# A change to a kernel

A Trainium2 kernel in raw Bass. Each change is traced through the code before it is run; then its result is given, and at the end why.

## The inputs

From the reference program:

~~~python
D_MODEL = 1024
BATCH = 1
SEQ = 256
DEPTH = 2
D_FF = 2816
NORM_EPS = 1e-6
LRU_WIDTH = 512
LRU_HEADS = 8
LRU_HEAD_DIM = LRU_WIDTH // LRU_HEADS
LRU_CONV_WIDTH = 4
LRU_C = 8.0
MLA_HEADS = 8
QK_NOPE_DIM = 64
QK_ROPE_DIM = 32
V_HEAD_DIM = 64
Q_LORA_RANK = 384
KV_LORA_RANK = 256
ROPE_THETA = 10000.0
Q_BLOCK = 128
CONV_CH = 512
CONV_WIDTH = 31
N_BRANCH = 3
IN_A = 2 * LRU_WIDTH
IN_B = Q_LORA_RANK + KV_LORA_RANK + QK_ROPE_DIM
IN_C = 2 * CONV_CH
IN_G = N_BRANCH * D_MODEL
D_IN = IN_A + IN_B + IN_C + IN_G
MAX_POS_OFFSET = 4096
HEAD_DIM = 64
FOX_HEADS = 4
NSA_HEADS = 8
NSA_KV_GROUPS = 2
DIL_HEADS = 4
MIX_WIDTH = (FOX_HEADS + NSA_HEADS + DIL_HEADS) * HEAD_DIM
DIL_PATTERNS = ((128, 1), (512, 4), (2048, 16))
ROPE_THETA_2 = 500000.0
ROPE_DIM = HEAD_DIM // 4
CMP_BLOCK = 32
CMP_STRIDE = 16
CMP_HIDDEN = 4 * HEAD_DIM
SEL_BLOCK = 64
SEL_TOPK = 16
NSA_WINDOW = 512
CONV_WIDTH_2 = 3
RMS_EPS = 1e-6
NEG_INF = -1e30
FORCE_SCORE = 1e9
N_IN = sum(IN_SPLITS)
def setup_inputs(seed=0):
    out = dict(first_inputs(seed))
    for name, value in second_inputs(seed + 1).items():
        if name != "x":
            out[name + "_2"] = value
    return out
def setup_inputs(seed=0):
    import zlib
    import numpy as np
    out = dict(_drawn_inputs(seed))
    spreads = {}
    factors = {'ffn1_norm': 3.328,
     'lru_b_gate': 32.303,
     'q_norm': 8.0,
     'kv_norm': 5.043,
     'conv_ln_g': 2.842,
     'ffn2_norm': 3.959,
     'b_nsa_gate_2': 8.0,
     'cmp_pos_k_2': 4.987,
     'conv_b_2': 4.937,
     'conv_ln_b': 5.925,
     'conv_b_out': 3.657}
    for name, (base, spread) in spreads.items():
        noise = np.random.default_rng([zlib.crc32(name.encode()), seed]).standard_normal(out[name].shape)
        drawn = base * np.exp(spread * noise) if base else spread * noise
        out[name] = __import__('jax').numpy.asarray(drawn.astype(out[name].dtype))
    for name, factor in factors.items():
        out[name] = (out[name] * factor).astype(out[name].dtype)
    return out
~~~

## The kernel

This version passes the check below. Parts that the changes do not touch are left out, as marked.

~~~python
import concourse.bass as bass
from concourse import mybir
from contextlib import ExitStack
import numpy as np
F32 = mybir.dt.float32
F32R = mybir.dt.float32r
I32 = mybir.dt.int32
ACT = mybir.ActivationFunctionType
ALU = mybir.AluOpType
AX = mybir.AxisListType
T = 256
P = 128
D = 1024
KT = D // P
# ... lines 15 to 33 left out
UNIT_ORDER1 = ([("pa", i) for i in range(4)]
# ... lines 35 to 37 left out
               + [("O", i) for i in range(5)])
UNIT_BLOCKS1 = dict(pa=16, pb=16, lr=8, pc=16, uq=12, uk=16, A=12, B=12, C=12, O=16)
MIX1_UNITS = [8 if u in (("O", 3), ("O", 4)) else UNIT_BLOCKS1[u[0]] for u in UNIT_ORDER1]
UNITS1 = FFN_UNITS + MIX1_UNITS + FFN_UNITS
PARTED1 = [dict(lr=0, uq=0, uk=0, A=8, B=8, C=8).get(u[0], n) for u, n in zip(UNIT_ORDER1, MIX1_UNITS)]
# ... lines 43 to 60 left out
def first_steps():
# ... lines 62 to 66 left out
    for u in range(8):
        s.append(("A", u))
        if u and u % 2 == 0:
            s.append(("V", u // 2 - 1))
# ... lines 71 to 73 left out
    s.append(("V", 3))
# ... lines 75 to 85 left out
    return s + [("O", i) for i in range(5)]
# ... lines 87 to 91 left out
FREER = dict(pb="a", pc="v", pa="a", stat_lat="a", uq="v", uk="a", uv="a", lr="a", li="a", S="v", T="a", V="a",
             A="v", C="a", B="v", O="v", stat_mu="v", stat_ln="a", stat="a", up="v", down="v") | {("pa", 0): "v", ("pa", 1): "v"}
FIXED_BANK = dict(stat_lat=7, stat_mu=7, stat_ln=7, stat=7, T=6, V=7)
class Groups:
    def __init__(self, steps, freer=FREER, fixed=FIXED_BANK):
        self.mark, self.bank, self.freer = {}, {}, {}
        marks = 0
# ... lines 99 to 105 stand in the diff
                self.mark[g] = marks
                continue
            if kind.startswith("up"):
# ... lines 109 to 114 left out
            elif kind == "cmp":
# ... lines 116 to 126 left out
            self.before[g] = last.get(bank)
            if who is None:
                continue
# ... lines 130 to 132 left out
        self.marks, self.last = marks, last
class Signal:
    def __init__(self, sem, per, ahead=0):
        self.sem, self.per, self.ahead = sem, per, ahead
    def __call__(self, layer, n):
        return self.sem, layer * self.per + (self.ahead * self.per + n)
def layer_steps1():
    ffn = lambda w: [(f"up{w}", j) for j in range(FT)] + [(f"down{w}", t) for t in range(KT)]
    return [("stat", 0)] + ffn(0) + [("stat", 1)] + STEPS1 + [("stat", 2)] + ffn(1)
def used_marks1(mark):
    out = [mark["up0", j] for j in range(FT)]
    out += [mark["down0", t] - 1 + half for t in range(KT) for half in range(2)]
    last = {("lr", 0): ("li", 1), ("uq", 0): ("uq", 1), ("uq", 2): ("uq", 3), ("uk", 0): ("uv", 1)}
    out += [mark[last.get(u, u)] for u in UNIT_ORDER1]
# ... lines 147 to 150 left out
FOX_HEADS, NSA_HEADS, DIL_HEADS, HD = 4, 8, 4, 64
GROUPS = 2
ATTN_SCALE = HD ** -0.5
CMP_BLOCK, CMP_STRIDE = 32, 16
N_CMP = (T - CMP_BLOCK) // CMP_STRIDE + 1
SLOT = 16
# ... lines 157 to 160 left out
KC, VC, NQ, KS, KW, FQ, FK, DQ, DK, FGATE = 0, 1, 2, 6, 7, 8, 10, 12, 14, 16
F_TILES = [(2 * i, 2 * i + 1) for i in range(8)] + [(16,)]
ROTATED = {0: (KC,), 1: (2, 3), 2: (4, 5), 3: (KS, KW), 6: (12, 13), 7: (14, 15)}
PAIRS2 = [(kind, i) for i in range(4) for kind in ("sel", "win")] + [("fox", 0), ("fox", 1), ("dil", 0), ("dil", 1)]
NPAIR = len(PAIRS2)
NSA_LAST = 8
LAST_OF_TILE = {m for m in range(NSA_LAST) if m % 2} | set(range(NSA_LAST, NPAIR))
O2_TILE = dict(fox=0, sel=2, win=2, dil=6)
# ... lines 169 to 186 stand in the diff
    s = MIX2_FIRST + [("SS", 0)]
    for m in range(NPAIR + 1):
# ... lines 189 to 196 stand in the diff
    s = list(MIX2_FIRST)
# ... lines 198 to 233 stand in the diff
UNIT_BLOCKS2 = dict(f=16, va=16, vb=4 * VB_COLS // P, ca=16, cmp=16, O=16)
UNITS2 = [8 if u == ("f", 8) else UNIT_BLOCKS2[u[0]] for u in UNIT_ORDER2] + FFN_UNITS
FFN2_AT = len(UNIT_ORDER2)
UNIT_OF2 = {u: n for n, u in enumerate(UNIT_ORDER2)}
def layer_steps2():
    return (STEPS2[:2] + [("stat", 0)] + STEPS2[2:] + [("stat", 1)] + [("up0", j) for j in range(2)] + [("stat", 2)] + [("up0", j) for j in range(2, FT)]
            + [("down0", t) for t in range(KT)] + [("stat", 3)])
def used_marks2(mark):
    both = {("va", 0): ("va", 1), ("vb", 0): ("vb", 1)}
    out = [mark[both.get(u, u)] for u in UNIT_ORDER2]
# ... lines 244 to 247 left out
CONST2, NCONST2 = columns([("perm", P), ("dil", 384), ("pick", FOX_HEADS * P), ("cmp_bias", 2 * SLOT), ("cmp_keep", 2 * SLOT),
# ... lines 249 to 254 left out
def build(nc, io):
    with ExitStack() as ctx:
# ... lines 257 to 320 left out
        with ExitStack() as phase:
# ... lines 322 to 326 left out
            h1 = sbuf("h1", [P, 4, 2 * SLOT], F32, phase)
            h_rep = sbuf("h_rep", [P, 2, 4, 2 * SLOT], F32, phase)
            k_cmp = sbuf("k_cmp", [P, 2 * SLOT], F32, phase)
# ... lines 330 to 332 left out
            p_cmp = sbuf("p_cmp", [P, 2 * NSA_HEADS, SLOT], F32, phase)
# ... lines 334 to 339 left out
        with ExitStack() as phase:
            feat = sbuf("feat", [P, 17, T], F32, phase)
            sbuf("offset_win", [P, 32], F32, phase)
            win = sbuf("win", [P, WIN], F32, phase)
# ... lines 344 to 349 left out
        banks = [ctx.enter_context(nc.psum_tensor(f"bank{b}", [P, 512], F32)) for b in range(4)]
        scores2 = ctx.enter_context(nc.psum_tensor("scores2", [P, 2, 512], F32))
        banks += [scores2[:, e] for e in range(2)]
        banks += [ctx.enter_context(nc.psum_tensor(f"bank{b}", [P, 512], F32)) for b in (6, 7)]
# ... lines 354 to 363 left out
        class Work:
# ... lines 365 to 380 left out
            def wait_banks_free(self, pe, layer, groups, taken=()):
                latest = {}
                for group in taken:
                    who, n = self.g.freer[group]
                    latest[who] = max(latest.get(who, n), n)
                for group in groups:
# ... lines 387 to 389 left out
                    latest[who] = max(latest.get(who, -10 ** 9), n - (self.freed[who].per if wrapped else 0))
# ... lines 391 to 455 left out
        work2 = Work("2", layer_steps2(), FREER2, FIXED_BANK2)
# ... lines 457 to 465 left out
        rotated = signal("rotated", 6)
        win_cleared = signal("win_cleared", 1)
        win_copied = signal("win_copied", 1)
# ... lines 469 to 481 left out
        max2_ready = signal("max2_ready", NPAIR)
        exp2_ready = signal("exp2_ready", NPAIR)
        sums2_ready = signal("sums2_ready", NPAIR)
        probs2_ready = signal("probs2_ready", 2 * NPAIR)
# ... lines 486 to 507 left out
        def load_unit(sp, s, src, more=0):
# ... lines 509 to 511 left out
            sp.dma_start(raw[:, s % RAW_SLOTS, 0:n], src).then_inc(stream.raw_full[s % RAW_SLOTS].sem, 16)
        def split_hi(act, s, more=0, half=0):
# ... lines 514 to 519 left out
            if parted:
                last = act.activation(w_hi[:, s % SPLIT_SLOTS, 0:parted], raw[:, s % RAW_SLOTS, 0:parted], ACT.Copy)
            if parted < n:
                count = (n - parted) // P
                cut = LAT_BLOCKS if unit_kind(s) == ("uq", 2) else count
                last = act.activation(whole_part(s, 0, cut), raw[:, s % RAW_SLOTS, parted:parted + cut * P], ACT.Copy)
                if cut < count:
                    last = act.activation(whole_part(s, cut, count - cut), raw[:, s % RAW_SLOTS, parted + cut * P:n], ACT.Copy)
            last.then_inc(stream.hi_ready.sem, 1)
        def split_hi_part(act, s, half):
# ... lines 530 to 534 left out
            act.activation(w_hi[:, s % SPLIT_SLOTS, at], raw[:, s % RAW_SLOTS, at],
                           ACT.Copy).then_inc(stream.hi_ready.sem if half else half_hi_ready.sem, 1)
# ... lines 537 to 570 left out
        def first_products(pe, nm, work, l, m, groups, stat, alone=0):
# ... lines 572 to 582 left out
            stat()
            for n, (out, s, half) in enumerate(outs):
# ... lines 585 to 592 left out
        def by_tiles(pe, work, l, groups, tile_ready, tile_used=None, stat_after=None, stat=None, alone=0):
            outs = [(work.out(g)[:, half * T:half * T + T], s, half) for g, s in groups for half in range(2)]
            order = [(k, outs[2 * n:2 * n + 2]) for n in range(2) for k in range(alone)] + [(k, outs) for k in range(alone, KT)]
            for k, some in order:
# ... lines 597 to 609 left out
                if k == stat_after and some[-1] == outs[-1]:
                    stat()
# ... lines 612 to 619 left out
        def norm_pe(pe, work, nm, l, n, tokens=False):
            pe.wait_ge(*nm.sq_summed(l, KT * n + KT))
            pe.wait_ge(*work.bank_free(l, ("stat", n)))
            bank = work.out(("stat", n))
# ... lines 624 to 632 left out
        def square_sums_pe(pe, work, nm, l, n, tiles):
            if tiles[0] == 0:
                pe.wait_ge(*work.bank_free(l, ("stat", n)))
            for t in tiles:
                pe.wait_ge(*nm.sq_ready(l, KT * n + t + 1))
                last = pe.matmul(work.out(("stat", n))[:, 0:T], ones, sq[:, t % 2], start=t == 0, stop=t == KT - 1)
                last.then_inc(nm.sq_summed.sem, 1)
        def norm_act_root(act, work, nm, l, n, into, width=T, loaded=False):
            if not loaded:
                act.preload_act_table_set(LOG_EXP)
            act.wait_ge(*work.done(l, ("stat", n)))
            act.activation(into[:, 0:width], work.out(("stat", n))[:, 0:width], ACT.Ln, scale=1.0 / D, bias=eps_col)
            act.drain().then_inc(work.freed_sem(("stat", n)), 1)
# ... lines 646 to 672 left out
        def square(act, nm, l, k, src, parity):
            act.wait_ge(*nm.sq_summed(l, k - 2))
            act.activation(sq[:, parity], src, ACT.Square).then_inc(nm.sq_ready.sem, 1)
# ... lines 676 to 766 left out
        def ffn_act(act, l, w, at, then, split):
            up, down, work = f"up{w}", f"down{w}", work1
            def gated(j, more, parity, split_next):
# ... lines 770 to 773 left out
                act.activation(hid_hi[:, more + j], hid[:, parity], ACT.Copy).then_inc(hid_hi_ready.sem, 1)
# ... lines 775 to 855 left out
        def load_loop(sp, src, at, count, skip=0):
# ... lines 857 to 917 left out
        def mixer1_pe(pe, l):
# ... lines 919 to 924 left out
            for kind, i in STEPS1[3:]:
# ... lines 926 to 945 left out
                if kind == "S":
# ... lines 947 to 951 left out
                    continue
                if kind == "T":
                    transpose_pe(pe, work, l, g, probs_ready(l, i + 1), probs1, i % 2)
                    continue
                if kind == "V":
# ... lines 957 to 965 left out
                    continue
                if kind == "Cg":
# ... lines 968 to 971 left out
                    continue
# ... lines 973 to 997 left out
                elif kind in ("A", "C", "B"):
                    for k in range(KT if kind != "C" else 0):
                        product(pe, out[:, 0:T], s, k, h_hi[:, k], h_lo[:, k], k == 0, k == KT - 1)
                    if i == 0:
                        pe.wait_ge(*(ya_made(l, 1) if kind == "A" else cv_made(l, 1) if kind == "C" else work.taken(l, ("V", 3))))
                    for k in range(4):
                        y = dict(A=xa, B=o1, C=conv)[kind][:, k]
                        last = whole_product(pe, out[:, T:2 * T], s, k, y, k == 0, k == 3)
                elif kind == "O":
# ... lines 1007 to 1017 left out
        def mixer1_act(act, l, split):
            work, at1 = work1, LAYER1_AT[l] + MIX1_AT
            for kind, i in EVAC1:
# ... lines 1021 to 1027 left out
                if kind == "pb":
                    act.wait_ge(*work.done(l, g))
                    for half in range(2):
                        t, src = 2 * i + half, out[:, half * T:half * T + T]
                        if t < 5:
                            act.activation(scr[:, t], src, ACT.Square, bias=col("b_pb", t))
                            last = act.activation(lat[:, t], src, ACT.Identity, bias=col("b_pb", t))
                        else:
                            last = act.activation(key_pe[64:P], src[64:P], ACT.Identity, bias=col("b_pb", 5, rows=slice(64, P)))
# ... lines 1037 to 1065 left out
                elif kind == "uq":
                    if i == 0:
                        act.wait_ge(*key_turned(l, 1))
                        act.activation(k1[64:P], key_pe[64:P].unsqueeze(1).to_broadcast([64, QKV_HEADS, T]),
                                       ACT.Copy).then_inc(key_rope_ready.sem, 1)
                    act.wait_ge(*work.done(l, g))
                    act.activation(q1[0:64, 2 * i:2 * i + 2], out[0:64, :].rearrange("p (h t) -> p h t", h=2),
                                   ACT.Copy).then_inc(q_nope_ready.sem, 1)
                elif kind == "uk":
                    act.wait_ge(*work.done(l, g))
                    for e in range(2):
                        last = act.activation(k1[0:64, 4 * i + e:4 * i + 4:2],
                                              out[64 * e:64 * e + 64, :].rearrange("p (h t) -> p h t", h=2), ACT.Copy)
                    last.then_inc(work.freed_sem(g), 1)
                elif kind == "uv":
                    act.wait_ge(*work.done(l, g))
                    act.activation(v1[:, i], out[:, :], ACT.Copy).then_inc(work.freed_sem(g), 1)
# ... lines 1083 to 1109 left out
                elif kind == "T":
                    act.wait_ge(*work.done(l, g))
                    if i >= 2:
                        act.wait_ge(*work.done(l, ("V", i // 2 - 1)))
                    act.activation(probs_t1[:, i % 2, :], out[:, 0:384], ACT.Copy).then_inc(work.freed_sem(g), 1)
                    if i + 2 >= QKV_HEADS:
                        split.until(at1 + UNIT_OF["A", i] + AHEAD)
                elif kind == "V":
                    act.wait_ge(*work.done(l, g))
                    act.activation(o1[:, i], out[:, 0:T], ACT.Copy).then_inc(work.freed_sem(g), 1)
                elif kind in ("A", "B", "C"):
# ... lines 1121 to 1126 left out
                    if kind == "C":
                        act.activation(y_b[:, i % 2], out[:, T:2 * T], ACT.Identity,
                                       bias=col("b_pw", i)).then_inc(work.freed_sem(g), 1)
                        if i == KT - 3:
                            split.until(at1 + UNIT_OF["O", 1])
                        for j in due(i, KT):
                            act.wait_ge(*merge_step(l, 2 * KT + j + 1))
                            act.activation(m_hi[:, j], merged[:, j], ACT.Copy).then_inc(m_hi_ready.sem, 1)
                        if i == KT - 1:
                            split.until(at1 + UNIT_OF["O", 2])
# ... lines 1137 to 1154 left out
                elif kind == "O":
# ... lines 1156 to 1191 left out
        def mixer1_dve(dve, l, split):
# ... lines 1193 to 1214 left out
            for kind, i in EVAC1:
# ... lines 1216 to 1314 left out
                elif kind in ("A", "B", "C"):
                    if kind == "A":
# ... lines 1317 to 1323 left out
                        continue
# ... lines 1325 to 1336 left out
                    if kind == "C":
                        for j in due(i, KT):
                            low_merged(j)
                        if i == KT - 1:
                            split.until(at1 + UNIT_OF["O", 2])
# ... lines 1342 to 1351 left out
                elif kind == "O":
                    dve.wait_ge(*work.done(l, g))
                    for half, t in enumerate(O_TILES[i]):
# ... lines 1355 to 1361 left out
        def c2(name, n=0, rows=slice(0, P), width=1):
# ... lines 1363 to 1365 left out
        def pair2(m):
            kind, i = PAIRS2[m]
            if kind in ("sel", "win"):
                k, at = (KS, 0) if kind == "sel" else (KW, GROUPS * HD)
# ... lines 1370 to 1372 left out
            q, k, at = (FQ, FK, 0) if kind == "fox" else (DQ, DK, 256)
            bias = fox_bias[:, 2 * i:2 * i + 2] if kind == "fox" else c2("dil", width=384).unsqueeze(1).to_broadcast([P, 2, 384])
# ... lines 1375 to 1378 left out
        def mixer2_pe(pe, l):
# ... lines 1380 to 1382 left out
            first_products(pe, n2, work, l, 0, [(("f", i + 1), at2 + i) for i in range(2)], lambda: None)
            norm_pe(pe, work, n2, l, 0, tokens=True)
            pe.wait_ge(consts2_in.sem, 16)
# ... lines 1386 to 1394 stand in the diff
                if g == ("K", 0):
                    weights_ready(pe, at2 + UNIT_OF2["O", 3])
                if g in UNIT_OF2 and kind != "O":
# ... lines 1398 to 1404 stand in the diff
                elif kind == "R":
                    for half, t in enumerate(ROTATED[i]):
                        last = pe.matmul(out[:, half * T:half * T + T], c2("perm", width=P), feat[:, t], start=True, stop=True)
                elif kind in ("va", "vb"):
# ... lines 1409 to 1415 stand in the diff
                    pe.wait_ge(*win_split(l, 1))
                    for j in range(8):
                        at = 512 * i + 32 * (j + 8 * (kind == "cmp"))
                        last = tokens_product(pe, out[:, 0:2 * P], s, 2 * P * j, 2 * P, win_hi[:, at:at + P], win_lo[:, at:at + P],
                                              kind == "ca" and j == 0, kind == "cmp" and j == 7)
                elif kind == "ct":
                    for t in range(4):
                        last = pe.transpose(out[:, P * t:P * t + P], h1_rows[:, t // 2, P * (t % 2):P * (t % 2) + P], ident)
                elif kind == "c2":
                    pe.wait_ge(*rep_ready(l, 1))
                    for e in range(GROUPS):
                        rows = slice(64 * e, 64 * e + 64)
                        for t in range(2):
                            pe.matmul(out[rows, 0:SLOT], v2("w2k", HD * t, width=HD), h1[:, t, SLOT * e:SLOT * e + SLOT],
# ... lines 1430 to 1433 left out
                elif kind == "SC":
                    pe.wait_ge(*rotated(l, 3))
                    for q in range(2):
                        for tile in range(4):
                            at = 2 * SLOT * (4 * q + tile)
                            last = pe.matmul(out[:, at:at + 2 * SLOT], feat[:, NQ + tile, q * P:(q + 1) * P], k_cmp[:],
                                             start=True, stop=True)
                elif kind == "TC":
# ... lines 1442 to 1444 left out
                elif kind == "cum":
                    pe.wait_ge(*decay_summed(l, 1))
                    for half in range(2):
                        last = pe.matmul(out[:, half * T:half * T + T], c2("pick", P * (2 * i + half), slice(0, FOX_HEADS), P),
                                         decay[:, 3], start=True, stop=True)
                elif kind == "SS":
                    q, k = pair2(i)[:2]
                    need = {0: 3, 10: 6}.get(i)
                    if need:
                        pe.wait_ge(*rotated(l, need))
                    both = [slice(0, 64), slice(64, P)]
                    for e, rows in enumerate(both):
                        pe.matmul(scores2[:, e, 0:P], feat[rows, q, 0:P], feat[rows, k, 0:P], start=True, stop=True)
                    for e, rows in enumerate(both):
# ... lines 1459 to 1463 left out
                elif kind in ("V", "W"):
                    values = pair2(i)[2]
                    more = PAIRS2[i][0] == "win"
# ... lines 1467 to 1472 left out
                elif kind == "J":
# ... lines 1474 to 1476 left out
                elif kind in ("K", "O"):
                    if kind == "K" or i == 0:
                        pe.wait_ge(*o2_split(l, O_NEEDS[i if kind == "K" else KT - 1]))
                    for t in range(KT) if kind == "K" else O2_UNITS[i]:
                        for j in [i if kind == "K" else KT - 1]:
                            k, half, s = O_ORDER[j], t % 2, at2 + UNIT_OF2["O", t // 2]
                            at = slice((half * KT + k) * P, (half * KT + k + 1) * P)
                            into, hi, lo = banks[t // 2][:, half * T:half * T + T], w_hi[:, s % SPLIT_SLOTS, at], w_lo[:, s % SPLIT_SLOTS, at]
                            skip = half == 1
# ... lines 1486 to 1491 stand in the diff
        v_tile = lambda i: v_own[:, 2 * i:2 * i + 2].rearrange("p e d -> p (e d)")
        def tile_of(m):
            kind, i = PAIRS2[m]
            return O2_TILE[kind] + i
        SPLIT_AT = {("J", 0): 1, ("J", 1): 2, ("W", 8): 3, ("W", 9): 4, ("W", 10): 5, ("W", 11): 6}
# ... lines 1497 to 1502 stand in the diff
                g = (kind, i)
                out = work.out(g)
                if g in UNIT_OF2 and g in MIX2_FIRST and g != ("vb", 1):
# ... lines 1506 to 1525 stand in the diff
                    act.activation(v2a[:, i], out[:, :], ACT.Identity, scale=rinv[:, T + i:T + i + 1]).then_inc(work.freed_sem(g), 1)
                elif kind == "forget":
                    act.wait_ge(*forget_abs(l, 1))
                    act.activation(decay[:, 2], decay[:, 1], ACT.Exp, scale=-1.0).then_inc(forget_exp.sem, 1)
                elif kind == "high":
# ... lines 1531 to 1538 left out
                elif kind == "cmp":
                    act.activation(h1_rows[:, i], out[:, 0:2 * P], ACT.Gelu_apprx_tanh).then_inc(work.freed_sem(g), 1)
                elif kind == "ct":
                    act.activation(h1[:], out.rearrange("p (a c) -> p a c", a=4)[:, :, 0:2 * SLOT], ACT.Copy).then_inc(work.freed_sem(g), 1)
                elif kind == "c2":
                    act.activation(v_cmp[:], out[:, P:P + HD], ACT.Copy)
                    act.activation(k_cmp[0:64, 0:SLOT], out[0:64, 0:SLOT], ACT.Copy)
                    act.activation(k_cmp[64:P, SLOT:2 * SLOT], out[64:P, 0:SLOT], ACT.Copy).then_inc(work.freed_sem(g), 1)
                elif kind == "SC":
                    act.wait_ge(*cmp_shifted(l, 1))
                    act.activation(p_cmp[:], p_cmp[:], ACT.Exp).then_inc(cmp_exp.sem, 1)
                elif kind == "TC":
                    act.activation(p_cmp_t[:], out[:, 0:T], ACT.Copy).then_inc(work.freed_sem(g), 1)
                elif kind == "exp":
                    act.wait_ge(*max2_ready(l, i + 1))
                    for e in range(2):
                        for q, at in enumerate((slice(0, P), slice(P, 384))):
# ... lines 1556 to 1559 left out
                elif kind == "norm":
                    act.wait_ge(*sums2_ready(l, i + 1))
                    for e in range(2):
                        for q, at in enumerate((slice(0, P), slice(P, 384))):
# ... lines 1564 to 1566 left out
                elif kind == "T":
                    if i >= 2:
                        act.wait_ge(*work.done(l, values2(i // 2 - 1)[0]))
                    act.activation(probs_t2[:, i % 2, :], out[:, 0:384], ACT.Copy).then_inc(work.freed_sem(g), 1)
                elif kind == "W" and i < NSA_LAST:
# ... lines 1572 to 1578 stand in the diff
                    for half, t in enumerate(O2_UNITS[i]):
                        square(act, n2, l, KT + t + 1, out[:, half * T:half * T + T], t % 2)
                    if i < 2:
# ... lines 1582 to 1586 left out
        def mixer2_dve(dve, l, split):
# ... lines 1588 to 1598 left out
            mask = lambda name, q: c2(name, SLOT * q, width=SLOT).unsqueeze(1).to_broadcast([P, NSA_HEADS, SLOT])
            spread = lambda r: row_cmp[:, r].unsqueeze(2).to_broadcast([P, 2 * NSA_HEADS, SLOT])
            dve.memset(k_cmp[:], 0.0)
# ... lines 1602 to 1607 stand in the diff
                    split.until(at2 + UNIT_OF2[g] + AHEAD)
                if kind == "low":
                    split.until(at2 + UNIT_OF2[i])
                if kind == "win_low":
                    dve.wait_ge(*win_hi_ready(l, 1))
                    dve.tensor_tensor(win_lo[:], win[:], win_hi[:].bitcast(F32), ALU.subtract).then_inc(win_split.sem, 1)
# ... lines 1614 to 1616 left out
                if kind == "R":
                    tiles = ROTATED[i]
                    n, width = len(tiles), len(tiles) * T
                    part = feat[:, tiles[0]:tiles[0] + n]
# ... lines 1621 to 1625 left out
                    dve.tensor_tensor(part, part, wide(cos2), ALU.mult)
                    dve.drain()
                    dve.tensor_tensor(part, part, rot, ALU.add).then_inc(rotated.sem, 1)
                    if i == 3:
                        split.until(at2 + UNIT_OF2["vb", 1] + AHEAD)
                elif g == ("f", 8):
# ... lines 1632 to 1634 left out
                    dve.drain()
                    dve.tensor_scalar(decay[:, 0], decay[:, 0], v2("b_forget", rows=slice(0, FOX_HEADS)), None, ALU.add)
                    dve.drain()
# ... lines 1638 to 1644 stand in the diff
                        last = dve.tensor_tensor(w, w, v2(name, width=16).unsqueeze(2).to_broadcast([P, 16, 32]), ALU.add)
                    last.then_inc(win_made.sem, 1)
                elif g == ("vb", 1):
# ... lines 1648 to 1650 left out
                elif kind == "ct":
                    dve.wait_ge(*work.taken(l, g))
                    for t in range(2):
                        last = dve.tensor_copy(h_rep[:, t], h1[:, 2 + t].unsqueeze(1).to_broadcast([P, 4, 2 * SLOT]))
                    last.then_inc(rep_ready.sem, 1)
                elif kind == "c2":
                    dve.wait_ge(*work.taken(l, g))
                    dve.tensor_tensor(v_own[:], v_cmp[:].unsqueeze(1).to_broadcast([P, NSA_HEADS, HD]),
                                      c2("own", width=NSA_HEADS).unsqueeze(2).to_broadcast([P, NSA_HEADS, HD]),
                                      ALU.mult).then_inc(own_ready.sem, 1)
                elif kind == "SC":
                    dve.wait_ge(*work.done(l, g))
                    src = out[:, 0:2 * NSA_HEADS * SLOT].rearrange("p (h n) -> p h n", n=SLOT)
                    for q in range(2):
                        last = dve.scalar_tensor_tensor(per_q(p_cmp, q), per_q(src, q), ATTN_SCALE, mask("cmp_bias", q), ALU.mult, ALU.add)
# ... lines 1666 to 1670 left out
                elif kind == "SC_norm":
# ... lines 1672 to 1688 left out
                elif kind == "cum":
# ... lines 1690 to 1693 left out
                        dve.tensor_tensor(fox_bias[:, h, 0:P], causal[:, 0:P], c[:, 0:P], ALU.subtract)
                        last = dve.tensor_tensor(fox_bias[:, h, P:384], causal[:, P:384], c, ALU.subtract)
                    last.then_inc(work.freed_sem(g), 1)
                elif kind == "max":
                    bias = pair2(i)[3]
                    scores = ("SS", i)
                    dve.wait_ge(*work.done(l, scores))
                    if i >= 2:
                        dve.wait_ge(*work.done(l, ("T", 2 * i - 3)))
                    dve.scalar_tensor_tensor(probs2[:, i % 2], scores2[:, :, 0:384], ATTN_SCALE, bias, ALU.mult,
                                             ALU.add).then_inc(work.freed_sem(scores), 1)
                    dve.drain()
# ... lines 1706 to 1721 left out
                elif kind == "W" and i >= NSA_LAST:
# ... lines 1723 to 1726 left out
                elif kind == "O" and i < 3:
# ... lines 1728 to 1734 left out
                elif kind == "J":
                    pair = scr[:, 2 * i:2 * i + 2]
                    dve.wait_ge(*work.taken(l, ("W", 4 * i + 3)))
# ... lines 1738 to 1740 left out
                elif kind == "J_low":
                    pair = scr[:, 2 * i:2 * i + 2]
                    dve.wait_ge(*o2_hi_ready(l, SPLIT_AT["J", i]))
                    dve.tensor_tensor(o2_lo[:, 2 + 2 * i:4 + 2 * i], pair, o2_hi[:, 2 + 2 * i:4 + 2 * i].bitcast(F32),
                                      ALU.subtract).then_inc(o2_split.sem, 1)
        def scaled_output(dve, l, i):
            out = work2.out(("O", i))
            dve.wait_ge(*n2.sq_ready(l, KT + O2_UNITS[i][1] + 1))
            for half, t in enumerate(O2_UNITS[i]):
                dve.tensor_scalar(scr[:, t], out[:, half * T:half * T + T], v2("norm1", t), None, ALU.mult)
            dve.drain().then_inc(work2.freed_sem(("O", i)), 1)
        def post_norm_dve(dve, l, n, low, after_first=None):
# ... lines 1753 to 1763 left out
            if low is not None:
                dve.drain()
                for t in range(KT):
                    low(t)
# ... lines 1768 to 1774 left out
        def ffn2_act(act, l, split):
# ... lines 1776 to 1778 left out
            def high_part(j, more):
                act.wait_ge(*hid2_made(l, more + (j + 1)))
                act.activation(hid_hi[:, more + j], hid[:, j % 2], ACT.Copy).then_inc(hid2_hi_ready.sem, 1)
            def gated(j, more, split_next):
                parity, raw_ = j % 2, j < RAW_UNITS2
                src = scaled[:, parity] if raw_ else banks[j % 4]
# ... lines 1785 to 1788 left out
                act.activation(silu, src[:, 0:T], ACT.Identity, scale=wcol(more + j, 0, 2), bias=bcol(more + j, 0))
                act.activation(conv2[:, parity], src[:, T:2 * T], ACT.Identity, scale=wcol(more + j, 1, 2),
# ... lines 1791 to 1823 left out
        def ffn2_dve(dve, l, split):
# ... lines 1825 to 1830 left out
            def gated(j, more, split_next):
# ... lines 1832 to 1837 left out
                for back in (1, 2):
                    for half, into in enumerate((silu, conv2[:, parity])):
                        part = into[:, back:T]
                        last = dve.scalar_tensor_tensor(part, out[:, half * T:half * T + T - back],
                                                        wcol(more + j, half, 2 - back), part, ALU.mult, ALU.add)
# ... lines 1843 to 1866 left out
        def rotary(e, table, pos, whole, part, freq, phase, done):
# ... lines 1868 to 1874 left out
            for less in (6.28125, 0.0019350051879882812, 3.019915981956753e-07):
                e.drain()
                e.tensor_scalar(part, whole, -less, None, ALU.mult)
                e.drain()
                e.tensor_tensor(table, table, part, ALU.add)
# ... lines 1880 to 2032 left out
        def _(pool):
# ... lines 2034 to 2047 left out
                scale_x(pool, n1, l, 2)
                sum_squares(pool, n1, l, 2 * KT + 1)
                sum_squares(pool, n1, l, 3 * KT + 1)
# ... lines 2051 to 2056 stand in the diff
    k, c = w.shape
    return w.reshape(k // P, P, c).transpose(1, 0, 2).reshape(P, -1)
def unit(*parts):
# ... lines 2060 to 2065 left out
        for half in range(2):
# ... lines 2067 to 2072 left out
def mixer1_units(i, l):
# ... lines 2074 to 2083 left out
    for part in range(2):
        for t in range(4):
            b = np.zeros((P, P), w.dtype)
            for e in range(2):
                b[64 * e:64 * e + 64, 64 * e:64 * e + 64] = i["lru_w_gate"][l, 2 * t + e, :, 64 * part:64 * part + 64]
            gates.append(b)
    branches = dict(A=(0, "lru_w_out"), B=(1, "mla_w_o"), C=(2, "conv_w_out"))
    out = []
    for kind, n in UNIT_ORDER1:
# ... lines 2093 to 2104 left out
        elif kind in branches:
# ... lines 2106 to 2116 left out
def vec1_of(i, l):
# ... lines 2118 to 2120 left out
    by = dict(b_pb=cols(np.concatenate([b[1024:1664], kpe])), b_pc=cols(b[1696:2720]), b_pa=cols(b[0:1024]),
# ... lines 2122 to 2135 left out
def const_of(i):
# ... lines 2137 to 2143 left out
    parts = dict(ones=np.ones((P, P)), ident=np.eye(P), causal=causal_bias(), freq1=freq, phase1=phase,
# ... lines 2145 to 2153 left out
def mixer2_units(i, l):
    names = ("fq", "fk", "fv", "ff", "nq", "kc", "vc", "ks", "vs", "kw", "vw", "ng", "dq", "dk", "dv")
    widths = (256, 256, 256, 4, 512, 128, 128, 128, 128, 128, 128, 24, 256, 256, 256)
    w = dict(zip(names, np.split(i["w_in_2"][l], np.cumsum(widths)[:-1], axis=1)))
# ... lines 2158 to 2160 left out
    va = np.concatenate([w["fv"], w["dv"]], axis=1)
# ... lines 2162 to 2166 left out
    for kind, n in UNIT_ORDER2:
        if kind == "f":
            out.append(tiles_of(tiles, F_TILES[n]))
        elif kind in ("va", "vb"):
            out.append(unit(tile_blocks((va if kind == "va" else vb)[512 * n:512 * n + 512])))
        elif kind in ("ca", "cmp"):
            half = D * (kind == "cmp")
# ... lines 2174 to 2178 left out
def vec2_of(i, l):
    pos = lambda a: a.reshape(16, 2 * HD).T
    by = dict(norm1=cols(i["attn_post_norm_2"][l]),
# ... lines 2182 to 2189 left out
def const2_of():
# ... lines 2191 to 2203 left out
    n = np.arange(SLOT)
    keep = np.stack([(n[None] < N_CMP) & (n[None] * CMP_STRIDE + CMP_BLOCK - 1 <= (p + P * half)[:, None]) for half in range(2)], axis=1)
    own = np.zeros((P, NSA_HEADS))
    for head in range(NSA_HEADS):
        own[SLOT * head:SLOT * head + SLOT, head] = 1
    parts = dict(perm=perm, dil=dil, pick=pick.reshape(P, -1), cmp_bias=np.where(keep, 0.0, MASKED).reshape(P, -1),
# ... lines 2210 to 2234 left out
~~~

## The check

Each version is built for the chip and then run in the instruction-level simulator with its race detector on. The run must end, and the outputs must be finite and agree with the reference within bounds. A version can fail by a data race, a semaphore race, a deadlock, NaN or inf, wrong values, a read of memory that it has not written, or a refusal by the build. The simulator fills memory that was never written with NaN and refuses most reads of bytes that still belong to an earlier tile.

## Change 1, to the kernel above

~~~diff
--- before.py
+++ after.py
@@ -99,7 +99,7 @@
         self.freed_until, main, last, self.before = {"a": 0, "v": 0}, 0, {}, {}
         for kind, i in steps:
             g = (kind, i)
-            if kind in NOT_ON_PE:
+            if kind in NO_GROUP:
                 continue
             if kind == "K":
                 marks += 1
@@ -169,18 +169,17 @@
 O_ORDER = [2, 3, 4, 5, 0, 1, 6, 7]
 O_NEEDS = [1, 1, 2, 2, 3, 4, 5, 6]
 MIX2_FIRST = [("f", 1), ("f", 2), ("f", 3), ("vb", 0), ("R", 1), ("vb", 1), ("R", 2), ("R", 3), ("f", 0)]
-BETWEEN = {0: [("R", 0), ("f", 8)], 1: [("win", 1), ("win", 2), ("f", 5)], 2: [("win", 4), ("va", 0)], 3: [("va", 1)],
-           4: [("ca", 0), ("cmp", 0), ("ca", 1), ("cmp", 1)], 5: [("f", 6)], 6: [("c2", 0), ("cum", 0)], 7: [("f", 7)], 8: [("R", 7)],
-           9: [("J", 0), ("J", 1)], 10: [("K", 1), ("K", 2)], 11: [("K", 4)], 12: [("K", 6)]}
-BEHIND = {0: [("win", 0), ("f", 4)], 1: [("win", 3)], 5: [("ct", 0)], 6: [("cum", 1), ("R", 6)], 7: [("SC", 0)], 8: [("TC", 0)],
-          9: [("K", 0)], 10: [("K", 3)], 11: [("K", 5)]}
-HIGH_EARLY = {0: ("va", 0), 1: ("ca", 0), 5: ("O", 0), 6: ("O", 2), 8: ("O", 3)}
-HIGH_MID = {4: ("f", 7), 5: ("O", 1)}
-HIGH_LATE = {0: ("va", 1), 1: ("cmp", 0), 3: ("cmp", 1)}
-LOW_EARLY = {0: ("f", 5), 1: ("va", 1), 2: ("cmp", 0), 4: ("ca", 1), 5: ("f", 7), 6: ("O", 1)}
-LOW_MID = {1: ("ca", 0), 4: ("cmp", 1), 6: ("O", 2), 8: ("O", 3)}
-LOW_LATE = {0: ("va", 0), 4: ("f", 6), 5: ("O", 0)}
+HALVED = (("f", 5), ("f", 6), ("f", 7), ("va", 0), ("va", 1))
+BETWEEN = {0: [("R", 0), ("f", 8)], 1: [("open", ("f", 5))], 2: [("open", ("f", 6))], 3: [("ca", 0)], 4: [("ca", 1)],
+           5: [("open", ("va", 0))], 6: [("c2", 0), ("open", ("va", 1))], 7: [("cum", 0), ("open", ("f", 7))],
+           8: [("R", 7), ("J", 0), ("cum", 1)], 9: [("J", 1), ("K", 0)], 10: [("K", 2)], 11: [("K", 4)]}
+BEHIND = {0: [("f", 4)], 1: [("f", 5)], 2: [("f", 6)], 3: [("cmp", 0), ("R", 6)], 4: [("cmp", 1)], 5: [("ct", 0), ("va", 0)],
+          6: [("SC", 0), ("va", 1)], 7: [("f", 7), ("TC", 0)], 9: [("K", 1)], 10: [("K", 3)], 11: [("K", 5)], 12: [("K", 6)]}
+HIGH = {0: ("ca", 0), 1: ("cmp", 0), 2: ("ca", 1), 3: ("va", 0), 4: ("va", 1), 5: ("O", 0), 7: ("O", 2), 8: ("O", 3)}
+LOW_FIRST = {1: ("ca", 0), 3: ("cmp", 1), 4: ("va", 0), 5: ("f", 7), 8: ("O", 2)}
+LOW_LATER = {0: ("f", 6), 1: ("cmp", 0), 2: ("ca", 1), 4: ("va", 1), 5: ("O", 0), 7: ("O", 1), 8: ("O", 3)}
 NOT_ON_PE = ("win", "Cg")
+NO_GROUP = NOT_ON_PE + ("open",)
 def values2(m):
     return [(("W" if m in LAST_OF_TILE else "V"), m)] if 0 <= m < NPAIR else []
 def second_steps():
@@ -189,8 +188,8 @@
         s += [("T", 2 * m - 2)] if m else []
         s += BETWEEN.get(m, [])
         s += [("T", 2 * m - 1)] if m else []
+        s += [("SS", m + 1)] if m + 1 < NPAIR else []
         s += BEHIND.get(m, [])
-        s += [("SS", m + 1)] if m + 1 < NPAIR else []
         s += values2(m - 1)
     return s + [("O", i) for i in range(4)]
 def act_steps2():
@@ -198,36 +197,35 @@
     for m in range(NPAIR + 1):
         s += [("T", 2 * m - 2)] if m else []
         s += [("exp", m)] if m < NPAIR else []
-        s += [("high", HIGH_EARLY[m])] if m in HIGH_EARLY else []
-        s += [("norm", m)] if m < NPAIR else []
-        s += [("high", HIGH_MID[m])] if m in HIGH_MID else []
         s += BETWEEN.get(m, [])
         s += [("T", 2 * m - 1)] if m else []
-        s += [("high", HIGH_LATE[m])] if m in HIGH_LATE else []
         s += [("forget", 0)] if m == 0 else []
+        s += [("norm", m)] if m < NPAIR else []
+        s += [("win", 0)] if m == 2 else []
+        s += [("high", HIGH[m])] if m in HIGH else []
         s += BEHIND.get(m, [])
+        s += [("J_high", m - 8)] if m in (8, 9) else []
         s += [g for g in values2(m - 1) if g[0] == "W"]
     return s + [("O", i) for i in range(4)]
 def dve_steps2():
-    s = list(MIX2_FIRST)
-    for m in range(NPAIR + 2):
-        s += [("max", m)] if m < NPAIR else []
-        s += [g for g in values2(m - 2) if g[0] == "W"]
-        s += [("low", LOW_EARLY[m])] if m in LOW_EARLY else []
-        s += [("win_low", 0)] if m == 3 else []
+    s = MIX2_FIRST + [("max", 0), ("low", ("f", 5))]
+    for m in range(NPAIR + 1):
         s += [("sums", m)] if m < NPAIR else []
-        s += [("low", LOW_MID[m])] if m in LOW_MID else []
+        s += [("SC_norm", 0)] if m == 7 else []
+        s += [("low", LOW_FIRST[m])] if m in LOW_FIRST else []
+        s += BETWEEN.get(m, [])
+        s += [("max", m + 1)] if m + 1 < NPAIR else []
+        s += [("win", 0)] if m == 1 else [("win_low", 0)] if m == 2 else []
+        s += [("low", LOW_LATER[m])] if m in LOW_LATER else []
+        s += BEHIND.get(m, [])
         s += [("forget", m)] if 1 <= m <= 5 else []
-        s += [("SC_norm", 0)] if m == 8 else []
-        s += BETWEEN.get(m, [])
-        s += [("J_low", 0), ("J_low", 1)] if m == 9 else []
-        s += [("low", LOW_LATE[m])] if m in LOW_LATE else []
-        s += BEHIND.get(m, [])
+        s += [("J_low", m - 8)] if m in (8, 9) else []
+        s += [g for g in values2(m - 1) if g[0] == "W"]
     return s + [("O", i) for i in range(4)]
 STEPS2, ACT2, DVE2 = second_steps(), act_steps2(), dve_steps2()
 FREER2 = dict(f="v", R="v", va="a", vb="a", ca=None, cmp="a", ct="a", c2="a", SC="v", TC="a", cum="v", SS="v", T="a", V=None, W="v",
               J="v", O="v", stat="a", up="v", down="a") | {("W", m): "a" for m in range(NSA_LAST)}
-FIXED_BANK2 = dict(stat=7, SS=4, T=6, V=7, W=7) | {("O", i): i for i in range(4)}
+FIXED_BANK2 = dict(stat=7, SS=4, T=6, V=7, W=7) | {("J", 1): 7} | {("O", i): i for i in range(4)}
 WIN = 2 * 512 + 96
 O2_UNITS = [(0, 1), (2, 3), (4, 5), (6, 7)]
 UNIT_ORDER2 = [g for g in STEPS2 if g[0] in ("f", "va", "vb", "ca", "cmp", "O")]
@@ -1386,9 +1384,12 @@
             for kind, i in STEPS2[2:]:
                 if kind in NOT_ON_PE:
                     continue
+                opening = kind == "open"
+                kind, i = i if opening else (kind, i)
                 g = (kind, i)
+                part = (0, 1) if g not in HALVED else (0,) if opening else (1,)
                 out = work.out(g)
-                opens = kind not in ("V", "W", "cmp", "K", "O") or (kind in ("V", "W") and PAIRS2[i][0] != "win")
+                opens = part != (1,) and kind not in ("V", "W", "cmp", "K", "O") or (kind in ("V", "W") and PAIRS2[i][0] != "win")
                 from_psum = {"R": [("f", i)], "SC": [("c2", 0)], "ct": [("cmp", 1)], "SS": [("f", 5)] if i == NSA_LAST else [],
                              "V": [("T", 2 * i + 1)], "W": [("T", 2 * i + 1)], "J": [("TC", 0)]}.get(kind, [])
                 work.wait_banks_free(pe, l, [("O", n) for n in range(4)] if g == ("K", 0) else [g] if opens else [], from_psum)
@@ -1398,7 +1399,7 @@
                     s = at2 + UNIT_OF2[g]
                     weights_ready(pe, s)
                 if kind == "f":
-                    for half, t in enumerate(F_TILES[i]):
+                    for half in part if i < 8 else (0,):
                         for k in range(KT):
                             last = product(pe, out[:, half * T:half * T + T], s, half * KT + k, h_hi[:, k], h_lo[:, k],
                                            k == 0, k == KT - 1)
@@ -1409,7 +1410,7 @@
                     s = at2 + UNIT_OF2[kind, 0]
                     weights_ready(pe, s + 1)
                     width = 512 if kind == "va" else VB_COLS
-                    for k in range(KT):
+                    for k in range(KT // 2 * part[0], KT // 2 * (part[-1] + 1)):
                         last = tokens_product(pe, out[:, 0:width], s + k // 4, (k % 4) * width, width,
                                               h_hi[:, k, i * P:(i + 1) * P], h_lo[:, k, i * P:(i + 1) * P], k == 0, k == KT - 1)
                 elif kind in ("ca", "cmp"):
@@ -1486,6 +1487,8 @@
                             pe.matmul(into, hi, o2_hi[:, k], start=j == 0 and half == 0, stop=False, skip_group_check=skip)
                             pe.matmul(into, hi, o2_lo[:, k], start=False, stop=False, skip_group_check=skip)
                             last = pe.matmul(into, lo, o2_hi[:, k], start=False, stop=j == KT - 1, skip_group_check=skip)
+                if opening:
+                    continue
                 last.then_inc(work.done_sem.sem, 1)
                 if kind == "O" and i:
                     square_sums_pe(pe, work, n2, l, 1, {1: (0, 1), 2: (2, 3), 3: (4, 5, 6)}[i])
@@ -1497,6 +1500,16 @@
         def win_views(tile, par, e):
             v = feat[64 * e:64 * e + 64, tile].rearrange("p (n j a) -> p a j n", j=8, a=2)
             return v[:, par, :, 0:N_CMP], v[:, par, :, 1:N_CMP + 1]
+        def mixer2_pool(pool, l):
+            pool.wait_ge(*win_cleared(l, 1))
+            pool.wait_ge(*rotated(l, 4))
+            for which, tile in enumerate((KC, VC)):
+                for par in range(2):
+                    dst = win[64 * par:64 * par + 64, 512 * which:512 * which + 512].rearrange("p (j c) -> p j c", c=32)
+                    for e in range(GROUPS):
+                        for upper, src in enumerate(win_views(tile, par, e)):
+                            last = pool.tensor_copy(dst[:, 8 * upper:8 * upper + 8, SLOT * e:SLOT * e + N_CMP], src)
+            last.then_inc(win_copied.sem, 1)
         def mixer2_act(act, l, split):
             work, at2 = work2, LAYER2_AT[l]
             for kind, i in ACT2:
@@ -1506,20 +1519,11 @@
                     split.until(at2 + UNIT_OF2[g] + AHEAD)
                 if g == ("O", 0):
                     act.preload_act_table_set(LOG_EXP)
+                if kind == "open":
+                    continue
                 if kind in ("va", "vb", "cmp", "ct", "c2", "TC", "T", "W", "O"):
                     act.wait_ge(*work.done(l, g))
-                if kind == "win" and i < 4:
-                    which, par = i // 2, i % 2
-                    if i == 0:
-                        act.wait_ge(*win_cleared(l, 1))
-                        act.wait_ge(*rotated(l, 4))
-                    for e in range(GROUPS):
-                        for upper, src in enumerate(win_views((KC, VC)[which], par, e)):
-                            dst = win[64 * par:64 * par + 64, 512 * which:512 * which + 512].rearrange("p (j c) -> p j c", c=32)
-                            last = act.activation(dst[:, 8 * upper:8 * upper + 8, SLOT * e:SLOT * e + N_CMP], src, ACT.Copy)
-                    if i == 3:
-                        last.then_inc(win_copied.sem, 1)
-                elif g == ("win", 4):
+                if kind == "win":
                     act.wait_ge(*win_made(l, 1))
                     act.activation(win_hi[:], win[:], ACT.Copy).then_inc(win_hi_ready.sem, 1)
                 elif kind == "va":
@@ -1572,7 +1576,7 @@
                     act.activation(scr[:, PAIRS2[i][1]], out[:, 0:T], ACT.Copy).then_inc(work.freed_sem(g), 1)
                 elif kind == "W":
                     act.activation(o2_hi[:, tile_of(i)], out[:, 0:T], ACT.Copy).then_inc(o2_hi_ready.sem, 1)
-                elif kind == "J":
+                elif kind == "J_high":
                     act.wait_ge(*joined(l, i + 1))
                     act.activation(o2_hi[:, 2 + 2 * i:4 + 2 * i], scr[:, 2 * i:2 * i + 2], ACT.Copy).then_inc(o2_hi_ready.sem, 1)
                 elif kind == "O":
@@ -1602,6 +1606,8 @@
             dve.memset(win[:], 0.0).then_inc(win_cleared.sem, 1)
             dve.wait_ge(*n2.std_ready(l, 1))
             for kind, i in DVE2:
+                if kind == "open":
+                    continue
                 g = (kind, i)
                 out = work.out(g)
                 if g in UNIT_OF2 and g in MIX2_FIRST and g not in (("vb", 1), ("f", 0)):
@@ -1638,7 +1644,7 @@
                     dve.tensor_scalar(decay[:, 1], decay[:, 0], -1.0, None, ALU.mult)
                     dve.drain()
                     dve.tensor_tensor(decay[:, 1], decay[:, 1], decay[:, 0], ALU.max).then_inc(forget_abs.sem, 1)
-                elif g == ("win", 4):
+                elif kind == "win":
                     dve.wait_ge(*win_copied(l, 1))
                     for which, name in enumerate(("pos_k", "pos_v")):
                         w = win[:, 512 * which:512 * which + 512].rearrange("p (j c) -> p j c", c=32)
@@ -2051,6 +2057,8 @@
             for l in range(DEPTH):
                 for n in (0, 2, 3):
                     sum_squares(pool, n2, l, KT * n + 1)
+                    if n == 0:
+                        mixer2_pool(pool, l)
                     if n == 2:
                         scale_x(pool, n2, l, 3)
 def tile_blocks(w):
~~~

### Trace

1. The hunks in order.
- `Groups` skips `NO_GROUP`, so an `("open", g)` step gets no mark or bank.
- Schedule tables: f5, f6, f7, va0, va1 are halved. The `HIGH`/`LOW_*` tables are new, `SS m+1` moves ahead of `BEHIND`, and the ACT and DVE orders are rebuilt. DVE now runs `max m+1` after `BETWEEN[m]`.
- `FIXED_BANK2` puts `("J",1)` in bank 7.
- `mixer2_pe`: an opening step computes part (0,), the finishing step part (1,). Only the finish increments `done_sem`.
- `mixer2_pool` takes the `win` copies from ACT: `win_cleared`, `rotated`, `win_copied`.
- `mixer2_act`: `win` only splits high; `J` becomes `J_high`.
- `mixer2_dve` skips `open`, and `win` follows the Pool copies.
- The Pool block calls `mixer2_pool` after `n == 0`.

2. Units. Filtering `STEPS2` gives f1 0, f2 1, f3 2, vb0 3, vb1 4, f0 5, f8 6, f4 7, f5 8, f6 9, ca0 10, cmp0 11, ca1 12, cmp1 13, va0 14, va1 15, f7 16, O0..O3 17..20. `("open", ...)` has g[0] "open", so it adds no unit. PE opens in the same order, so the weight stream stays in order.

3. Can an opened group's bank be taken before it is finished? f5 opens at m=1; before its finish come only T1 (bank 6) and SS2 (banks 4 and 5). The same holds for f6. va0 opens at m=5; T9, SS6 and ct follow. va1 opens at m=6; T11, SS7 and SC follow. f7 opens at m=7; T13 and SS8 follow. ct and SC come just before va0 and va1 in group order, so a rotation over several main banks gives them a different bank. The rotation itself is left out (lines 109 to 126). `[g] if opens` makes the opening step wait for the bank; the finish, with part (1,), does not wait again.

4. Is accumulation across the gap right? An f half is a whole group (`k == 0`, `k == KT - 1`) at its own columns. The second half's start clears bits of a group already complete, and on the Trainium skill's PSUM page that clears bits, not data. va runs k 0..3, then 4..7, with start only at k=0. The finishing pass alone increments, so one mark per group agrees with `Groups`. Closed.

5. High splits, first, middle and last trips, supposing four split slots (the constant is left out). ACT m=0 splits to 10, needing unit 6, f8, in `BETWEEN[0]`. m=3 splits to 14, needing ca0, which PE runs in `BETWEEN[3]`; ca0 needs `win_split`, given by DVE at m=2 after ACT's `win` at m=2. m=5 splits to 17, needing 13, cmp1, in `BEHIND[4]`. m=7 reaches 19, needing va1 in `BEHIND[6]`. m=8 reaches 20, needing f7 in `BEHIND[7]`. No cycle appears.

6. Low splits. `("low", ("f", 5))` now stands before `sums 0`, and ACT's `norm 0` stands before `("high", ca0)`. Does DVE wait for a high part that ACT only makes after `norm 0`? ACT at f0 does `split.until(at2 + UNIT_OF2[g] + AHEAD)`, that is 5 + AHEAD. AHEAD is left out; 3 or more reaches unit 8 and no cycle exists. Not a finding. Later: m=3 low 13 follows `sums 3`, which is all ACT's `norm 3` needs before highs 13 and 14. m=5 low 16 follows `sums 5` likewise. These close.

7. Pool copies. Pool waits `win_cleared` and `rotated(l, 4)`; R1, R2, R3, R0 make four, and R0 follows f0, so both KC and VC stand in `feat`. The copies read only `feat` and write `win`, so no Pool instruction reads a previous Pool output. DVE waits `win_copied` before adding positions; a later layer's `feat` writes on DVE follow that wait. Both tensors are SBUF, legal for Pool. Closed.

8. J and K. J1 in bank 7 sits after W7 (end of m=8) and before W8 (end of m=9); it opens, so it waits for W7's freer, and W8 (fox) opens and waits for J1's. `o2_hi_ready` increments run J_high 0, J_high 1, W8..W11, matching `SPLIT_AT` 1..6. K0 needs split 1 (J_low 0, m=8), K2 needs 2 (m=9), K4 needs 3 (W8, end of m=9), K6 needs 5 (W10, end of m=11). Closed.

9. New neighbours on DVE. For m=7: `sums 7`, `SC_norm`, `BETWEEN[7]` = `cum 0` and a skipped `open`, then `max 8`. `PAIRS2[8]` is `("fox", 0)`, so its bias is `fox_bias[:, 0:2]`. `cum 0` ends:
`last = dve.tensor_tensor(fox_bias[:, h, P:384], causal[:, P:384], c, ALU.subtract)`, `last.then_inc(work.freed_sem(g), 1)`.
The next step begins `dve.wait_ge(*work.done(l, scores))`, then `dve.wait_ge(*work.done(l, ("T", 2 * i - 3)))`, then `scalar_tensor_tensor(probs2[...], ..., bias, ...)`. Is the write of `fox_bias` ordered before this read?

10. The waits are on PE: SS8 and T13. SS8 waits for its bank (freed by `max 7`, at m=6) and for f5. T13 depends on ACT's `norm 6` and the release of T12. The f7 opening between them waits for f7's own bank, not that of `cum 0`, the group just before it. PE therefore needs nothing that `cum 0` releases, and neither wait carries its completion. No drain stands in the printed lines from the cum increment to the max read; the only drain in `max` follows the read. Lines 1614 to 1616, at the head of the DVE loop, are left out.

11. Does queue order supply the order? The Trainium skill's VectorE page says the automatic DRAIN does not make a same-engine read-after-write safe, and reports stale tails from consecutive instructions. The last fox_bias write and the reader are consecutive DVE instructions. The kernel itself drains before adjacent dependent reads, as in `R` and in the forget chain. The page says one intervening op removes the stale read, but there is none here.

12. Was it covered before? The old order had `cum 0` in `BETWEEN[6]` and `cum 1` in `BEHIND[6]`, with `max 8` at the start of m=8; `max 7` and its drain stood between. The new order removes that.

13. The same at m=8: `BETWEEN[8]` is R7, J0, `cum 1`, followed at once by `max 9`, which reads `fox_bias[:, 2:4]`. Its waits are SS9 and T15, again PE only; SS9's bank was freed by `max 8`. The pattern repeats.

14. Weighing. Slots, banks, counts and the Pool move trace cleanly, apart from the unseen bank rotation, slot count and AHEAD constant. The unordered write and read of `fox_bias` at `cum 0` to `max 8` is met on every schedule, since it lies in DVE program order. A drain, or a wait that covers the write, hidden in lines 1614 to 1616 would be the only escape. The forecast is a data race in SBUF between two VectorE instructions.

Verdict before the run: it fails with a data race (chance of passing: 17 in 100).

### Result

The version failed with a data race.

~~~text
RaceCondition: Single-core race (core 0)
READ(fox_bias) without proper synchronization with prior op WRITE(fox_bias) which is DVE instruction #1303, but this READ is only synchronized with DVE instructions through #1301.
Prior Instruction I-16231 : DVE TensorTensor wait:S[group_done_2]>=185 out=[dt.float32@fox_bias_set:[[1536, 128], [1, 128]]] in=[dt.float32@const_set+256:[[736, 128], [1, 128]], dt.float32@bank3_set:[[512, 128], [1, 128]]] op=AluOpType.subtract 
Current Instruction I-16237 : DVE TensorScalarPtr wait:S[group_done_2]>=186 out=[dt.float32@probs2_set:[[1536, 128], [1, 768]]] in=[dt.float32@scores2_set:[[1024, 128], [512, 2], [1, 384]], 0.125, dt.float32@fox_bias_set:[[1536, 128], [1, 768]]] op0=AluOpType.mult reverse0=False op1=AluOpType.add reverse1=False apply_transpose=False is_tensor_scalar_addr=False is_scalar_tensor_tensor=True is_tensor_tensor_scan=False negate_second_output=False  update:S[freed_by_vector_2]++1
~~~

## Why change 1 failed

Another version passed the same check. Against the failing version:

~~~diff
--- before.py
+++ after.py
@@ -1703,6 +1703,8 @@
                 elif kind == "max":
                     bias = pair2(i)[3]
                     scores = ("SS", i)
+                    if PAIRS2[i][0] == "fox":
+                        dve.drain()
                     dve.wait_ge(*work.done(l, scores))
                     if i >= 2:
                         dve.wait_ge(*work.done(l, ("T", 2 * i - 3)))
~~~

The new `dve_steps2` runs `BETWEEN[m]` and then at once `("max", m + 1)`, and the last step of `BETWEEN[7]` that DVE runs is `("cum", 0)`, since it skips the `open` after it. The message pairs I-16231, a TensorTensor writing 128 columns at the start of `fox_bias` (the `fox_bias[:, h, 0:P]` line, likely h=0), with I-16237, the `scalar_tensor_tensor` of `max 8` reading `fox_bias[:, 0:2]`, 768 columns. The reader waits only for PE marks (`("SS", 8)` and `("T", 13)`); the drain printed in that branch comes after it. So it is ordered only through #1301, before write #1303. The message and the VectorE page give the rule: queue order does not cover a same-engine read after write.

The old order had `max 7`, with its drain, between `cum 0` and `max 8`.

The repair's `dve.drain()` before the wait, for `fox` pairs, empties the pipe and so cures the order, for `max 9` after `cum 1` too.

A chip's harm is unclear (not run). Three further writes by the same loop separate the reported write from the reader, and the page says one intervening op removes a stale read. The last write, h=1 columns P:384, directly precedes the reader, yet is read only after 512 other columns; the page's measured stale cases are a scalar operand and a copy of the tail.

The trace in hindsight. Steps 9 to 11 decided it: the `cum 0` to `max 8` pair, waits that reach only PE, and no drain between. Step 12 rightly named what protected the old order, and step 13's `max 9` fault is the same pattern, drained in the passing version. Step 11 argued from the last `fox_bias` write; the message names an earlier one, by the same missing order. The result settles the escape left in step 14: no drain or covering wait in the left-out loop head orders this pair. The passing version also shows, in the simulator, that no fault lay in what steps 3, 5 and 6 could not see (the bank rotation, the slot count and `AHEAD`), as all those orders are unchanged there; it does not show their values. Step 10's reading, that neither wait carries the completion of `cum 0`, is borne out by the message.

To carry over. When a reordering of a VectorE step list puts a consumer right behind its producer, look for a drain or a wait on the producer itself between them; waits on another engine's marks do not order the pair unless that engine waited for the producer.
